# A change to a kernel

A Trainium2 kernel in raw Bass. Each change is traced through the code before it is run; then its result is given, and at the end why.

## The inputs

From the reference program:

~~~python
D_MODEL = 1024
BATCH = 1
SEQ = 256
DEPTH = 2
D_FF = 2816
GDN_HEADS = 8
GDN_DK = 128
GDN_DV = 128
CONV_K = 4
CHUNK = 64
MLA_HEADS = 8
Q_LORA = 384
KV_LORA = 256
QK_NOPE = 128
QK_ROPE = 64
V_HEAD = 128
ROPE_THETA = 10000.0
Q_BLOCK = 128
EPS = 1e-6
N_MOD = 9
GDN_QK = GDN_HEADS * GDN_DK
GDN_V = GDN_HEADS * GDN_DV
GDN_CONV_C = 2 * GDN_QK + GDN_V
MLA_QK = QK_NOPE + QK_ROPE
IN_SIZES = (GDN_CONV_C, GDN_V, GDN_HEADS, GDN_HEADS, Q_LORA, KV_LORA, QK_ROPE, D_MODEL, D_MODEL)
N_IN = GDN_CONV_C + GDN_V + 2 * GDN_HEADS + Q_LORA + KV_LORA + QK_ROPE + 2 * D_MODEL
MEM_LEN = 256
RMS_EPS = 1e-6
NEG_INF = -1e30
FOX_HEAD_DIM = 64
FOX_HEADS = (D_MODEL // 2) // FOX_HEAD_DIM
DIFF_QK_DIM = 64
DIFF_V_DIM = 2 * DIFF_QK_DIM
DIFF_HEADS = (D_MODEL // 2) // DIFF_V_DIM
ATTN_IN_WIDTH = 3 * FOX_HEADS * FOX_HEAD_DIM + FOX_HEADS + DIFF_HEADS * (4 * DIFF_QK_DIM + DIFF_V_DIM)
MLSTM_HEADS = 4
MLSTM_V_DIM = D_MODEL // MLSTM_HEADS
MLSTM_QK_DIM = MLSTM_V_DIM // 2
def setup_inputs(seed=0):
    out = dict(first_inputs(seed))
    for name, value in second_inputs(seed + 1).items():
        if name != "x":
            out[name + "_2"] = value
    return out
def setup_inputs(seed=0):
    import zlib
    import numpy as np
    out = dict(_drawn_inputs(seed))
    spreads = {}
    factors = {'mla_q_lat_gain': 7.07,
     'mla_kv_lat_gain': 3.098,
     'mla_q_norm': 7.186,
     'mla_k_norm': 7.267,
     'mix_norm_2': 4.035,
     'xattn_norm_2': 8.0,
     'mem_norm_2': 8.0,
     'ffn_norm_2': 4.45,
     'diff_lq2_2': 4.779,
     'diff_lk2_2': 8.0,
     'diff_subln_2': 7.915,
     'mlstm_b_i_2': 8.0,
     'mlstm_head_norm_2': 8.0,
     'ffn_conv_b_2': 4.237,
     'final_norm_2': 2.812}
    for name, (base, spread) in spreads.items():
        noise = np.random.default_rng([zlib.crc32(name.encode()), seed]).standard_normal(out[name].shape)
        drawn = base * np.exp(spread * noise) if base else spread * noise
        out[name] = __import__('jax').numpy.asarray(drawn.astype(out[name].dtype))
    for name, factor in factors.items():
        out[name] = (out[name] * factor).astype(out[name].dtype)
    return out
~~~

## The kernel

This version passes the check below. Parts that the changes do not touch are left out, as marked.

~~~python
from contextlib import ExitStack
import math
import numpy as np
import concourse.bass as bass
from concourse import mybir
F32 = mybir.dt.float32
I32 = mybir.dt.int32
ALU = mybir.AluOpType
ACT = mybir.ActivationFunctionType
AXX = mybir.AxisListType.X
P = 128
T = 256
D = 1024
KD = D // P
DEPTH = 2
DFF = 2816
NF = DFF // P
EPS = 1e-6
RING = 5
AHEAD = 3
CONV_QUICK = (4, 7, 10, 13, 16)
# ... lines 22 to 27 stand in the diff
MH = 8
FH = 8
DH = 4
LH = 4
XH = 4
# ... lines 33 to 46 left out
SLABS_1 = 33 + 16 + 3 + 8 + 4 + 3 + 2 + 4 + 4 + 33
SLABS_2 = 2 * (9 + 4 + 4 + 16 + 33)
# ... lines 49 to 86 left out
    at, out = 0, {}
# ... lines 88 to 108 left out
def build(nc, wstream, astream, crow, xT, memT, pos, par1, par2, pars, const, outT):
    ctx = ExitStack()
    with ctx:
# ... lines 112 to 130 left out
        std = sb("std", [P, T])
        ms = sb("ms", [P, T])
# ... lines 133 to 136 left out
        arena = sb("arena", [P, 26200])
        psum = ctx.enter_context(nc.psum_tensor("psum", [P, 8, 512], F32))
# ... lines 139 to 150 left out
        def S(name, j=0):
            a = CS[name][0] + j
            return psm[:, a:a + 1]
        def area(at, *shape):
            n = int(np.prod(shape))
            v = arena[:, at:at + n]
            if len(shape) == 1:
                return v
            names = "abcd"[:len(shape)]
            kw = {m: s for m, s in zip(names, shape)}
            return v.rearrange(f"p ({' '.join(names)}) -> p {' '.join(names)}", **kw)
        hidden = area(0, NF, T)
        gate4 = area(6144, 4, T)
# ... lines 164 to 170 left out
        up_tokens = area(20992, 4, 4, P)
        out_quads = area(0, 12, P)
        out_tokens = area(6144, 4, 4, P)
        out_sums = area(14336, 2, 4, 4, P)
        fox_quads = area(16896, 12, P)
        fox_sums = area(18432, 2, 4, 4, P)
# ... lines 177 to 181 left out
        TMP = 14336
# ... lines 183 to 223 left out
        vd = area(10240, 2, 4, P)
        fr = area(11264, 2, T)
        memx = area(TMP + 9216, KD, T)
        h2 = aring[:, 0:2].rearrange("p a (b t) -> p (a b) t", t=T)
        og = area(4096, 8, T)
        xv = area(8192, 2, 1024)
# ... lines 230 to 238 left out
        RT = 132
# ... lines 240 to 245 left out
        def bank(b, n=1, w=512):
            return psum[:, b:b + n, 0:w]
        slab_used = sem("slab_used")
# ... lines 249 to 251 left out
        operands_of_dve = sem("operands_of_dve")
        inputs_for_act = sem("inputs_for_act")
        operands_of_act = sem("operands_of_act")
        functions_for_dve = sem("functions_for_dve")
        sems = dict(operands_of_act=operands_of_act, functions_for_dve=functions_for_dve, operands_of_dve=operands_of_dve, inputs_for_act=inputs_for_act)
        landed = [sem(f"slab_landed{s}") for s in range(RING)]
# ... lines 258 to 260 left out
        early_landed = [sem(f"early_slab_landed{n}") for n in range(EARLY - RING)]
# ... lines 262 to 277 left out
        out_summed = sem("out_summed")
# ... lines 279 to 295 left out
        def col(at, b, n=1):
            return small[:, at + b:at + b + n]
        def heads_plan(kind):
# ... lines 299 to 317 left out
            if kind == "mlstm":
                for i in range(LH):
                    u.append(dict(maps=[([qa[:, i]], [qa[:, 4 + i]])],
                                  v=[[xv[:, t, i * 256 + j * P:i * 256 + (j + 1) * P] for j in range(2)]
                                     for t in range(2)], out=[h[:, 2 * i], h[:, 2 * i + 1]],
                                  causal=True, kind=kind, start=True, stop=True))
            if kind == "mem":
                for i in range(XH):
                    u.append(dict(maps=[([xq[:, 2 * i], xq[:, 2 * i + 1]], [xk[:, 2 * i], xk[:, 2 * i + 1]])],
# ... lines 327 to 335 left out
            if kind == "fox":
                return 6 + j // 2 % 2
            if kind == "diff":
                return 6 if j < DH - 1 else 7
            return 6 + j % 2
# ... lines 341 to 349 stand in the diff
        first_down += [DEPTH * SLABS_1 + (layer + 1) * (SLABS_2 // 2) - 11 for layer in range(DEPTH)]
        quarter_sums = dict(M1=(0, 0), M2=(0, 2), M6=(0, 1), M5=(2, 0), M7=(2, 1), M3=(1, 0), M4=(3, 0))
        up_banks = dict(M1=(0, 0), M2=(0, 2), M6=(0, 1), M5=(1, 1), M7=(1, 2), M3=(1, 0), M4=(0, 3))
        quick_up = [SLABS_1 - 33, SLABS_1, 2 * SLABS_1 - 33]
        block = ctx.enter_context(nc.Block())
        @block.sync
        def _(sp):
# ... lines 357 to 359 left out
            for k in range(EARLY):
# ... lines 361 to 364 left out
                if k < RING:
                    sp.dma_start(ring[:, k], wstream[k]).then_inc(landed[k], 16)
                else:
                    sp.dma_start(early_slabs[:, k - RING], wstream[k]).then_inc(early_landed[k - RING], 16)
            b = HEAD + AHEAD
            for i in range(EARLY, SLABS):
# ... lines 371 to 381 left out
                sp.wait_ge(slab_used, i - RING + 1)
                sp.dma_start(ring[:, i % RING], wstream[i]).then_inc(landed[i % RING], 16)
# ... lines 384 to 388 left out
        def _(pool):
# ... lines 390 to 393 left out
            def weight_sums(first, s):
                i = first + s
                w = ring[:, i % RING].rearrange("p (a t) -> p a t", a=4)
                new = up_sums[:, s % 2].rearrange("p a u t -> p a (u t)")
                pool.wait_ge(landed[i % RING], landing(i))
                pool.wait_ge(slab_used, max(i - 1, first))
                nc.gpsimd.tensor_tensor(new[:, 0], w[:, 2], w[:, 3], ALU.add)
                nc.gpsimd.tensor_tensor(new[:, 1], w[:, 0], w[:, 2], ALU.subtract).then_inc(first_sums, 1)
# ... lines 402 to 420 left out
            for layer, n in ((0, FH), (1, LH)):
                pool.wait_ge(forgets_ready, layer + 1)
                pool.dma_start(forgets[layer, 0:n], fr[0:n, 0]).then_inc(forgets_out, 16)
# ... lines 424 to 428 left out
        def _(pe):
            cnt = Count()
            at = [0]
            quick_slabs = [0]
            def slab_wait(i):
                pe.wait_ge(landed[i % RING], landing(i))
            def tile_at(slot, t, n=P):
                return ring[:, slot, t * P:t * P + n]
            def fresh():
                pe.wait_ge(bank_free, cnt.value("bank_free"))
# ... lines 439 to 445 stand in the diff
                mm = block_products(at[0] % RING, quick_sums(quick, job), quick_bank(quick, job), rhs,
                                    lambda: pe.wait_ge(out_summed, ready), out_tokens)
                mm.then_inc(slab_used, 1)
                at[0] += 1
            def linear(nt, kt, rhs, event=None, tps=TPS, burst=False, after={}, hold=None, late=None, quick=()):
                pe.wait_ge(bank_free, cnt.value("bank_free", 0 if late is None else -1))
                left = nt * kt
                t = 0
                job = 0
                for n in range(nt):
                    if n // 2 in quick:
                        if n % 2 == 0:
                            if job >= 3:
                                pe.wait_ge(bank_free, cnt.value("bank_free", job - 2))
                            quick_slab(job, rhs, quick)
                            left -= TPS
                            job += 1
                        if n in after:
                            after[n]()
                        continue
                    if n % 2 == 0:
                        if job >= 3 and not burst:
                            pe.wait_ge(bank_free, cnt.value("bank_free", job - 2))
                        job += 1
                    out = psum[:, (job - 1) % 4, (n % 2) * T:(n % 2 + 1) * T]
                    for k in range(kt):
                        if event and n == 0:
                            pe.wait_ge(sems[event], cnt.next(event))
                        if n == 0 and k == late:
                            fresh()
                        if n == 0 and k == hold:
                            pe.wait_ge(operands_of_dve, cnt.next("operands_of_dve"))
                        if t == 0:
                            slab_wait(at[0])
                        mm = pe.matmul(out, lhsT=tile_at(at[0] % RING, t), rhs=rhs(k), start=k == 0,
                                       stop=k == kt - 1)
                        t += 1
                        left -= 1
                        if t == tps or left == 0:
                            mm.then_inc(slab_used, 1)
                            at[0] += 1
                            t = 0
                    if n in after:
                        after[n]()
                cnt.seen["bank_free"] += job
            def gate_products(cols):
                slot = at[0] % RING
# ... lines 493 to 495 left out
                for k in range(KD):
                    g = k % groups
                    mm = pe.matmul(psum[cols * g:cols * g + cols, 0, 0:T], lhsT=tile_at(slot, k, cols), rhs=h[:, k],
# ... lines 499 to 502 left out
            def first_slab(v, where):
                slot = at[0] % RING
                slab_wait(at[0])
                pe.wait_ge(bank_free, cnt.value("bank_free", -1))
                for some in ((0, 1, 2, 3, 4, 5), (6, 7)):
                    for n in range(2):
                        for k in some:
                            if n == 0:
                                pe.wait_ge(operands_of_dve, cnt.next("operands_of_dve"))
                            mm = pe.matmul(psum[:, 4 + n, 0:T + 1], lhsT=tile_at(slot, where(n, k)), rhs=v[:, k],
                                           start=k == 0, stop=k == KD - 1)
                        if n == 0 and some[0] == 0:
# ... lines 515 to 521 stand in the diff
                    for m in range(4):
                        x1, x2, t = rhs(2 * m), rhs(2 * m + 1), tokens[:, m]
                        w, v = dict(M1=(tile_at(slot, m), x1[:, 0:P]),
                                    M2=(tile_at(slot, 4 + m), x2[:, 0:P]),
                                    M3=(new[:, 3, m], x2[:, P:T]),
                                    M4=(tile_at(slot, 12 + m), t[:, 3]),
# ... lines 528 to 533 stand in the diff
            def conv_pairs(layer, rhs, event, after):
                cnt.seen[event] += KD
                for s in range(NF):
                    slot = at[0] % RING
                    slab_wait(at[0])
# ... lines 539 to 542 left out
                    if s in CONV_QUICK:
                        if CONV_QUICK.index(s):
                            pe.wait_ge(bank_free, cnt.value("bank_free", CONV_QUICK[CONV_QUICK.index(s) - 1] + 1))
                        nth = len(CONV_QUICK) * layer + CONV_QUICK.index(s) + 1
                        mm = block_products(slot, up_sums[:, nth % 2], 4, rhs, lambda: pe.wait_ge(conv_sums, nth))
                    else:
                        for n in range(2):
                            for k in range(KD):
                                if s == 0 and n == 0:
                                    pe.wait_ge(sems[event], cnt.value(event, k + 1 - KD))
                                mm = pe.matmul(psum[:, s % 4, n * T:(n + 1) * T],
                                               lhsT=tile_at(slot, 8 * n + 4 * (k % 2) + k // 2), rhs=rhs(k),
# ... lines 555 to 560 left out
            def early_pairs():
                for k in range(KD):
# ... lines 563 to 566 left out
                    else:
                        pe.wait_ge(early_landed[k - RING], 16)
# ... lines 569 to 598 left out
            def quick_pairs(rhs, event):
# ... lines 600 to 602 left out
                for s in range(1, NF):
                    slot = at[0] % RING
                    new = up_sums[:, s % 2]
# ... lines 606 to 612 left out
                    if s == 1:
                        for n in range(2):
                            for m in range(4):
                                for a in range(2):
                                    if n == 0:
                                        pe.wait_ge(sems[event], cnt.value(event, 2 * m + a + 1 - KD))
# ... lines 619 to 621 left out
                    else:
                        for name, (bk, c) in up_banks.items():
# ... lines 624 to 628 left out
                            for m in range(4):
                                x1, x2, t = rhs(2 * m), rhs(2 * m + 1), up_tokens[:, m]
                                w, v = dict(M1=(tile_at(slot, m), x1[:, 0:P]),
                                            M2=(tile_at(slot, 4 + m), x2[:, 0:P]),
                                            M3=(new[:, 3, m], x2[:, P:T]),
                                            M4=(tile_at(slot, 12 + m), t[:, 3]),
                                            M5=(new[:, 0, m], t[:, 0]),
                                            M6=(new[:, 2, m], t[:, 1]),
                                            M7=(new[:, 1, m], t[:, 2]))[name]
                                mm = pe.matmul(out, lhsT=w, rhs=v, start=m == 0 and name in ("M1", "M5"),
                                               stop=m == 3, skip_group_check=True)
                    mm.then_inc(slab_used, 1)
                    at[0] += 1
                cnt.seen["bank_free"] += NF
            def tokens_out(nslab, lhs):
# ... lines 644 to 649 stand in the diff
                                           lhsT=lhs(k)[:, t * P:(t + 1) * P],
                                           rhs=ring[:, at[0] % RING, k * T:(k + 1) * T], start=k == 0,
                                           stop=k == KD - 1)
                    mm.then_inc(slab_used, 1)
                    at[0] += 1
                cnt.seen["bank_free"] += nslab
            def down():
                first = at[0]
                rounds = first_down.index(first)
                units = [(p, m) for p in range(KD // 2) for m in range(NF // 2)]
                for j in range(11):
                    slot = at[0] % RING
                    new = down_sums[:, j % 2]
# ... lines 663 to 703 left out
            def norm():
# ... lines 705 to 709 left out
            def token_roots():
# ... lines 711 to 714 left out
            def memory_filler():
# ... lines 716 to 718 left out
                def fill(kind, tiles):
                    for f in range(done[0], done[0] + tiles):
                        job, a, k = f // TPS, f // KD % 2, f % KD
                        slot = (first + job) % RING
# ... lines 723 to 746 left out
            def spread_roots(bank, groups=range(4), width=2 * T, event=products_for_dve):
# ... lines 748 to 751 left out
                mm.then_inc(event, 1)
# ... lines 753 to 1077 left out
            for layer in range(DEPTH):
# ... lines 1079 to 1086 left out
                linear(20, KD, lambda k: h[:, k], event="operands_of_act",
                       after={7: latent_norms, 9: decay_columns, 15: lambda: sum_heads(sq)})
# ... lines 1089 to 1097 left out
            def fox_token_roots():
                pe.wait_ge(bank_free, cnt.value("bank_free", FOX_QUICK[-1] + 1))
                token_roots()
            linear(16, KD, lambda k: h[:, k], event="operands_of_dve", after={1: norm, 9: norm_memory, 13: fox_token_roots},
                   quick=FOX_QUICK)
# ... lines 1103 to 1105 left out
            for t in range(2):
                mm = pe.transpose(psum[:, 5, t * P:(t + 1) * P], fr[:, 0, t * P:(t + 1) * P], ident)
# ... lines 1108 to 1116 left out
            early(OUT_EARLY[1])
            sum_heads(sq[:, 0:4], width=T)
            early(OUT_EARLY[2])
            roots_ready()
            spread_roots(4, width=T)
# ... lines 1122 to 1128 stand in the diff
            for t in range(2):
                mm = pe.transpose(psum[:, 5, t * P:(t + 1) * P], fr[:, 1, t * P:(t + 1) * P], ident)
            mm.then_inc(products_for_dve, 1)
            fresh()
            fill = memory_filler()
# ... lines 1134 to 1143 left out
            linear(8, KD, lambda k: h[:, k], event="operands_of_dve", quick=OUT_QUICK)
            cross(1)
            norm()
            assert at[0] == SLABS, at[0]
        @block.scalar
        def _(act):
# ... lines 1150 to 1153 left out
            def norm(kt, shift=None, dst=None, squared=False, std=std[:]):
# ... lines 1155 to 1160 left out
                E(std, psum[:, 7, 0:T], ACT.Ln, bias=epsc[:, 0:1], scale=1.0 / (kt * P)).then_inc(functions_for_dve, 1)
                act.drain()
                E(std, std, ACT.Exp, scale=-0.5).then_inc(functions_for_dve, 1)
# ... lines 1164 to 1184 left out
            def early_swiglu_gate():
                for s in range(NF):
# ... lines 1187 to 1192 left out
                    E(gate4[:, s % 4], psum[:, s if s < EARLY else s % 4, 0:T], ACT.Silu).then_inc(functions_for_dve, 1)
# ... lines 1194 to 1201 left out
            def memory_evacuator(layer):
                first = DEPTH * SLABS_1 + layer * (SLABS_2 // 2) + 9 + 4
                done = [0]
                def evacuate(kind, tiles):
                    before = done[0] // TPS
                    done[0] += tiles
                    for job in range(before, done[0] // TPS):
                        act.wait_ge(slab_used, first + job + 1)
                        bank = psum[:, memory_bank(kind, job)].rearrange("p (a t) -> p a t", a=2)
                        n = 2 * (job % 4)
                        dst = xk[:, n:n + 2] if job < 4 else xvm[:, :, n * P:n * P + T]
                        E(dst, bank, ACT.Identity).then_inc(memory_moved, 1)
# ... lines 1214 to 1224 left out
            def in_place(dst, func, event="functions_for_dve", scale=1.0, bias=0.0):
                act.wait_ge(inputs_for_act, cnt.next("inputs_for_act"))
                E(dst, dst, func, scale=scale, bias=bias).then_inc(sems[event], 1)
            def first_gate():
                act.wait_ge(inputs_for_act, cnt.next("inputs_for_act"))
                cnt.next("slab_used")
                E(gate4[:, 0], gate4[:, 0], ACT.Silu, bias=col(FIRST, 0)).then_inc(functions_for_dve, 1)
            def quick_swiglu_gate():
# ... lines 1233 to 1235 left out
                E(gate4[:, 2], psum[:, 2, 0:T], ACT.Silu).then_inc(functions_for_dve, 1)
# ... lines 1237 to 1241 left out
            def mixer(layer):
# ... lines 1243 to 1305 left out
                for g in range(2):
# ... lines 1307 to 1313 left out
                    def take(dst, bank, rows):
                        act.wait_ge(products_for_act, cnt.next("products_for_act"))
                        E(dst, blocks_of(bank, rows), ACT.Identity).then_inc(operands_of_act, 1)
# ... lines 1317 to 1338 left out
                for n, event in enumerate((operands_of_act, functions_for_dve)):
                    act.wait_ge(products_for_act, cnt.next("products_for_act"))
                    E(rs8[:, 4 * n:4 * n + 4].rearrange("p (b a) t -> p b (a t)", a=2), psum[:, 4:6, :], ACT.Identity
                      ).then_inc(event, 1)
# ... lines 1343 to 1380 left out
            def memory_attention():
# ... lines 1382 to 1388 left out
                def turned(i):
# ... lines 1390 to 1439 left out
            E(col(LAM, 0, 2), col(LAM, 0, 2), ACT.Exp).then_inc(functions_for_dve, 1)
# ... lines 1441 to 1461 left out
        def _(dve):
            cnt = Count()
            V = nc.vector
            D = dve.drain
            TS, TT, STT = V.tensor_scalar, V.tensor_tensor, V.scalar_tensor_tensor
# ... lines 1467 to 1487 left out
            def norm(src, kt, gain, dst, shifted=True):
# ... lines 1489 to 1504 left out
            def token_roots():
                dve.wait_ge(products_for_dve, cnt.next("products_for_dve"))
                V.tensor_copy(col(RT, 0, 2), psum[:, 5, 0:P + 1:P])
                D()
            def jobs(nt, kt, tps=TPS, per=2, first=0):
                for j in range((nt + per - 1) // per):
                    n = min(per, nt - per * j)
                    last = (per * j + n) * kt - 1
                    dve.wait_ge(slab_used, cnt.value("slab_used", last // tps + 1))
# ... lines 1514 to 1522 stand in the diff
                D()
                TT(new[:, 2], new[:, 0], w[:, 0], ALU.subtract)
                D()
                TT(new[:, 3], w[:, 1], new[:, 2], ALU.subtract).then_inc(out_summed, 1)
            def quick_ahead(first, src, quick):
# ... lines 1528 to 1536 stand in the diff
                        c = 4 + 4 * (quick.index(job) % 2)
                        pb = psum[:, at + 1].rearrange("p (a t) -> p a t", a=4)
                        D()
                        add_products(c, psum[:, at], pb[:, 0:2], pb[:, 1:3], lambda: None, turned)
                        TT(turned[:, c + 2], turned[:, 2], psum[:, at, 3 * P:], ALU.subtract)
                        D()
                        b = turned[:, c:c + 4].rearrange("p (a u) t -> p a (u t)", a=2)
                    yield n0, n, b
                    if job + 2 in quick[1:]:
                        out_weight_sums(first, job + 2, quick)
            def copy_out(nt, kt, dst, tps=TPS):
                for n0, n, b in jobs(nt, kt, tps):
                    V.tensor_copy(dst(n0, n), b).then_inc(bank_free, 1)
            def halves():
                for j in range(4):
# ... lines 1552 to 1555 left out
                    yield 2 * j, 2, psum[:, j].rearrange("p (a t) -> p a t", a=2)
# ... lines 1557 to 1588 left out
            def token_sums(src, dst, m, n):
                v = src[:, 2 * m:2 * m + 2 * n].rearrange("p (m j) (l t) -> p m j l t", j=2, l=2)
                t = dst[:, m:m + n]
                TT(t[:, :, 0], v[:, :, 0, 1], v[:, :, 0, 0], ALU.subtract)
                TT(t[:, :, 2], v[:, :, 1, 1], v[:, :, 0, 1], ALU.subtract)
                D()
                TT(t[:, :, 1], v[:, :, 1, 1], t[:, :, 0], ALU.subtract)
                D()
                return TT(t[:, :, 3], t[:, :, 1], v[:, :, 1, 0], ALU.subtract)
            def weight_sums(first, j):
                i = first + j
                w = ring[:, i % RING].rearrange("p (a t) -> p a t", a=4)
                new = down_sums[:, j % 2].rearrange("p a u t -> p a (u t)")
                dve.wait_ge(landed[i % RING], landing(i))
# ... lines 1603 to 1605 left out
                TT(new[:, 1], w[:, 0], w[:, 2], ALU.subtract).then_inc(weights_summed, 1)
                D()
                TT(new[:, 2], new[:, 0], w[:, 0], ALU.subtract).then_inc(weights_summed, 1)
                D()
                TT(new[:, 3], w[:, 1], new[:, 2], ALU.subtract).then_inc(weights_summed, 1)
            def before_down(s, first):
# ... lines 1612 to 1617 left out
                if s == NF - 1:
                    D()
                    token_sums(hidden, down_tokens, s // 2, 1).then_inc(weights_summed, 1)
            def add_products(c, low, middle, high, wait, quads=quads):
                u2, u43, m1 = quads[:, 0:1], quads[:, 1:3], quads[:, 3:4]
                V.tensor_copy(quads[:, 3], low[:, 0:P])
                D()
                TT(quads[:, 0:c + 1:c], m1.broadcast_to((P, 2, P)),
                   low[:, P:3 * P].rearrange("p (a t) -> p a t", a=2), ALU.add)
                D()
                wait()
                TT(u43, u2.broadcast_to((P, 2, P)), high, ALU.add)
                D()
                wait()
                return TT(quads[:, c + 1:c + 4:2], u43, middle, ALU.add)
            def quick_swiglu(first, turn=None):
                rounds = quick_up.index(first)
                def second_weight_sums(s):
                    w = ring[:, (first + s) % RING].rearrange("p (a t) -> p a t", a=4)
                    new = up_sums[:, s % 2].rearrange("p a u t -> p a (u t)")
                    dve.wait_ge(first_sums, 20 * rounds + s - 1)
                    TT(new[:, 2], new[:, 0], w[:, 0], ALU.subtract).then_inc(second_sums, 1)
                    D()
                    TT(new[:, 3], w[:, 1], new[:, 2], ALU.subtract).then_inc(second_sums, 1)
                first_pair([gate4[:, 0], hidden[:, 0]]).then_inc(bank_free, 1)
# ... lines 1643 to 1645 left out
                token_sums(h, up_tokens, 0, 4).then_inc(second_sums, 1)
                first_hidden()
                for s in range(1, NF):
                    if s == 1:
                        cnt.next("slab_used")
                        dve.wait_ge(functions_for_dve, cnt.next("functions_for_dve"))
                        TT(hidden[:, 1], gate4[:, 2], psum[:, 2, T:2 * T], ALU.mult).then_inc(bank_free, 1)
# ... lines 1653 to 1658 left out
                    pb = psum[:, b + 1].rearrange("p (a t) -> p a t", a=4)
                    D()
                    add_products(c, psum[:, b], pb[:, 0:2], pb[:, 1:3], lambda: None).then_inc(inputs_for_act, 1)
                    TT(quads[:, c + 2], quads[:, 2], psum[:, b, 3 * P:], ALU.subtract).then_inc(bank_free, 1)
# ... lines 1663 to 1672 left out
            def down(gcol, turn=None, scaled_to=None, gain=None):
# ... lines 1674 to 1681 left out
                for j in range(11):
                    if j + 2 < 11:
                        weight_sums(first, j + 2)
                    if j in (2, 5, 8, 10):
# ... lines 1686 to 1694 left out
                        TT(quads[:, 6], quads[:, 2], psum[:, b + 3, 0:P], ALU.subtract).then_inc(bank_free, 1)
# ... lines 1696 to 1774 left out
            def swiglu(turn):
                first_pair([gate4[:, 0], hidden[:, 0]]).then_inc(bank_free, 1)
# ... lines 1777 to 1779 left out
                for s in range(1, NF):
                    dve.wait_ge(functions_for_dve, cnt.next("functions_for_dve"))
                    cnt.next("slab_used")
                    TT(hidden[:, s], gate4[:, s % 4], psum[:, s % 4, T:2 * T], ALU.mult).then_inc(bank_free, 1)
# ... lines 1784 to 1808 left out
            def conv_taps(dst, src, taps):
                nt = len(taps)
# ... lines 1811 to 1831 left out
            def attention(kind, scale, evacuate=None, tiles=()):
                units = heads_plan(kind)
                n = len(units)
                def stage(i):
# ... lines 1836 to 1862 left out
                    if kind == "fox":
# ... lines 1864 to 1866 left out
                        TT(nmx, f, mx, ALU.subtract).then_inc(inputs_for_act, 1)
                    elif kind == "mlstm":
# ... lines 1869 to 1871 left out
                        TT(col(EM, b * 2, 2), nmx, f, ALU.subtract).then_inc(inputs_for_act, 1)
# ... lines 1873 to 1985 left out
            def refine_roots(width=2 * T):
# ... lines 1987 to 1990 left out
                STT(out=r, in0=m, scalar=1.5, in1=r, op0=ALU.add, op1=ALU.mult).then_inc(operands_of_dve, 1)
# ... lines 1992 to 1999 left out
            def mixer_inputs(layer):
# ... lines 2001 to 2015 left out
                for c in range(2):
                    V.tensor_tensor_scan(out=ba[:, 0, c * P:(c + 1) * P], data0=ones, data1=ba[:, 1, c * P:(c + 1) * P],
                                         initial=0.0, op0=ALU.mult, op1=ALU.add)
# ... lines 2019 to 2051 left out
            def delta_rule(layer):
# ... lines 2053 to 2063 left out
                for g in range(2):
# ... lines 2065 to 2087 left out
                    TT(TTI, I8, EBS[0], ALU.subtract).then_inc(operands_of_dve, 1)
# ... lines 2089 to 2205 left out
            def cross(layer):
# ... lines 2207 to 2209 left out
                for n0, n, b in quick_jobs(first, OUT_QUICK):
                    TT(xq[:, n0:n0 + n], b, both(std[:]), ALU.mult).then_inc(bank_free, 1)
# ... lines 2212 to 2214 left out
            def conv_ffn(layer):
                root_of_mean(KD * P)
                first = DEPTH * SLABS_1 + (layer + 1) * (SLABS_2 // 2) - 33
                def sums_ahead(q):
                    i = first + q
                    w = ring[:, i % RING].rearrange("p (a t) -> p a t", a=4)
                    nth = len(CONV_QUICK) * layer + CONV_QUICK.index(q) + 1
                    new = up_sums[:, nth % 2].rearrange("p a u t -> p a (u t)")
                    dve.wait_ge(landed[i % RING], landing(i))
# ... lines 2224 to 2228 left out
                    TT(new[:, 3], w[:, 1], new[:, 2], ALU.subtract).then_inc(conv_sums, 1)
                for s in range(NF):
                    dve.wait_ge(slab_used, cnt.next("slab_used"))
                    if s in CONV_QUICK:
                        pb = psum[:, 5].rearrange("p (a t) -> p a t", a=4)
                        add_products(8, psum[:, 4], pb[:, 0:2], pb[:, 1:3], lambda: None)
                        TT(quads[:, 10], quads[:, 2], psum[:, 4, 3 * P:], ALU.subtract).then_inc(bank_free, 1)
# ... lines 2236 to 2340 left out
            for n0, n, b in quick_jobs(DEPTH * SLABS_1, FOX_QUICK, 17):
                if n0 < 8:
                    TT(qa[:, n0:n0 + n], b, both(std[:]), ALU.mult).then_inc(bank_free, 1)
                elif n0 < 16:
                    keys = kf[:, n0 - 8:n0 - 6] if n0 < 12 else kd[:, n0 - 12:n0 - 10]
                    TT(keys, b, both(std[:]), ALU.mult).then_inc(bank_free, 1)
                else:
                    parts = sq[0:32, 0:4]
                    V.memset(fr[:, 0], 0.0)
# ... lines 2350 to 2357 left out
                    TT(fr[0:32, 0], parts[:, 0], std[0:32], ALU.mult)
                    D()
                    TS(fr[:, 0], fr[:, 0], S("fox_bf"), None, ALU.add)
                if n0 == 4:
                    square_memory()
                if n0 == 12:
# ... lines 2364 to 2379 stand in the diff
                        a, b = CS[f"lq{i + 1}"][0], CS[f"lk{i + 1}"][0]
                        TT(ms[:, 64 * i:64 * i + 64], psm[:, a:a + 64], psm[:, b:b + 64], ALU.mult)
                    V.memset(std[:], 1.0)
                    TS(col(SUBLN, 0), S("subln"), 1.0 - LAMBDA_INIT, None, ALU.mult)
                    D()
                    V.tensor_reduce(col(LAM, 0, 2), ms[:, 0:128].rearrange("p (i d) -> p i d", i=2), AXX, ALU.add)
                    D().then_inc(inputs_for_act, 1)
                if n0 == 2:
                    dve.wait_ge(functions_for_dve, cnt.next("functions_for_dve"))
                    STT(out=fr[:, 0], in0=fr[:, 0], scalar=0.0, in1=fr[:, 1], op0=ALU.min, op1=ALU.subtract)
                    D()
                    V.tensor_tensor_scan(out=fr[:, 1], data0=std[:], data1=fr[:, 0], initial=0.0, op0=ALU.mult,
                                         op1=ALU.add)
                    D()
                    V.tensor_copy(fr[:, 0], fr[:, 1]).then_inc(operands_of_dve, 1)
                    D().then_inc(forgets_ready, 1)
                if n0 == 4:
                    dve.wait_ge(functions_for_dve, cnt.next("functions_for_dve"))
                    TT(col(LAM, 2), col(LAM, 0), col(LAM, 1), ALU.subtract)
                    D()
                    TS(col(LAM, 2), col(LAM, 2), LAMBDA_INIT, None, ALU.add)
# ... lines 2401 to 2410 left out
            refine_roots(T)
            STT(out=d4, in0=d4, scalar=col(SUBLN, 0), in1=spread_of(4, T), op0=ALU.mult, op1=ALU.mult
                ).then_inc(operands_of_dve, 1)
            cnt.seen["slab_used"] += 8
            residual(KD, None, scaled_to=h2, gain=lambda k: L2(0, "xattn", k), steps=halves())
# ... lines 2416 to 2425 stand in the diff
                    parts = sq[0:64, 0]
                    V.memset(fr, 0.0)
                    V.tensor_copy(parts, b[64:P, 0])
                    D()
                    TT(parts, parts, b[0:64, 0], ALU.add).then_inc(bank_free, 1)
                    D()
                    TT(fr[0:32, 0], parts[0:32], std[0:32], ALU.mult)
                    TT(fr[0:32, 1], parts[32:64], std[32:64], ALU.mult)
                    D()
                    TS(fr[:, 0], fr[:, 0], S("b_i"), None, ALU.add)
                    TS(fr[:, 1], fr[:, 1], S("b_f"), None, ALU.add)
            D()
# ... lines 2438 to 2446 stand in the diff
                    STT(out=gate4[:, 0], in0=fr[:, 1], scalar=0.0, in1=ms[:], op0=ALU.min, op1=ALU.subtract)
                    V.memset(std[:], 1.0)
                    D()
                    V.tensor_tensor_scan(out=fr[:, 1], data0=std[:], data1=gate4[:, 0], initial=0.0, op0=ALU.mult,
                                         op1=ALU.add)
                    D()
                    TT(fr[:, 0], fr[:, 0], fr[:, 1], ALU.subtract).then_inc(operands_of_dve, 1)
                    D().then_inc(forgets_ready, 1)
            dve.wait_ge(products_for_dve, cnt.next("products_for_dve"))
            V.tensor_copy(small[:, FC:FC + 16].rearrange("p (t e) -> p t e", t=2),
                          psum[:, 5, 0:T].rearrange("p (t e) -> p t e", t=2)[:, :, 0:8])
# ... lines 2458 to 2463 left out
            for k in range(KD):
                scaled(h[:, k], h[:, k], S("head", k), og[:, k])
# ... lines 2466 to 2472 left out
            first = DEPTH * SLABS_1 + SLABS_2 - 45
            quick_ahead(first, h, OUT_QUICK)
# ... lines 2475 to 2479 left out
            for a in range(2):
                v = h[:, 4 * a:4 * a + 4]
                TT(v, v, both(std[:], 4), ALU.mult).then_inc(result_ready, 1)
def weight_tiles(w):
    w = np.asarray(w)
    k, n = w.shape
    full = -(-n // P) * P
    if full != n:
        w = np.concatenate([w, np.zeros((k, full - n), w.dtype)], 1)
    return w.reshape(k // P, P, full // P, P).transpose(2, 0, 1, 3)
def narrow_groups(*groups):
    out = np.zeros((D, P), np.float32)
    for at, a in zip((0, 32, 64), groups):
        out[:, at:at + a.shape[1]] = a
    return out
def slabs_of(*parts, tps=TPS):
    tiles = np.concatenate([p.reshape(-1, P, P) for p in parts])
    n = -(-len(tiles) // tps)
    full = np.zeros((n, TPS, P, P), tiles.dtype)
    for s in range(n):
        part = tiles[s * tps:(s + 1) * tps]
        full[s, :len(part)] = part
    return full.transpose(0, 2, 1, 3).reshape(n, P, TPS * P)
# ... lines 2503 to 2508 stand in the diff
def quarter_pair_slabs(a, b):
    t = np.stack([weight_tiles(a), weight_tiles(b)], 1)
    return slabs_of(t.reshape(NF, 2, KD // 2, 2, P, P).swapaxes(2, 3))
def quarter_slabs(w):
    t = weight_tiles(w)
    n, k = t.shape[:2]
    units = t.reshape(n // 2, 2, k // 2, 2, P, P).transpose(0, 2, 1, 3, 4, 5).reshape(-1, 4, P, P)
    return slabs_of(units.reshape(-1, 4, 4, P, P).swapaxes(1, 2))
def halved_slabs(w):
    t = weight_tiles(w)
    return np.concatenate([slabs_of(t[:, 0:4]), slabs_of(t[:, 4:8])])
def token_slabs(w, per=T):
    w = np.asarray(w)
    k, n = w.shape
    return w.reshape(k // P, P, n // per, per).transpose(2, 1, 0, 3).reshape(n // per, P, k // P * per)
def cols(v):
    v = np.asarray(v).reshape(-1)
    return v.reshape(-1, P).T
def head_col(v):
    v = np.asarray(v).reshape(-1)
    return np.concatenate([v, np.zeros(P - len(v), v.dtype)])[:, None]
def lay_out(i):
    w, ada = [], []
    par1, par2 = [], []
    for l in range(DEPTH):
# ... lines 2534 to 2542 left out
        at = np.cumsum([0, 3072, 1024, 8, 8, 384, 256, 64, 1024, 1024])
# ... lines 2544 to 2550 left out
        w.append(slabs_of(weight_tiles(ku[:, :, :P].reshape(256, -1))))
        w.append(fills[13:15])
        w.append(slabs_of(weight_tiles(qu[:, :, :P].reshape(384, -1)), weight_tiles(qu[:, :, P:].reshape(384, -1)),
                          tps=12))
        w.append(token_slabs(ku[:, :, P:].reshape(256, -1), per=1024))
        w.append(fills[15:])
        w.append(slabs_of(weight_tiles(i["w_branch_a"][l])))
        w.append(block_slabs(slabs_of(weight_tiles(i["w_branch_b"][l])), OUT_QUICK))
        w.append(block_slabs(slabs_of(weight_tiles(i["w_out"][l])), LAST_QUICK))
        w.append(quarter_pair_slabs(i["ffn2_w1"][l], i["ffn2_w3"][l]))
        w.append(quarter_slabs(i["ffn2_w2"][l]))
        qn, kn = np.asarray(i["mla_q_norm"][l]), np.asarray(i["mla_k_norm"][l])
        par1.append(np.concatenate([
# ... lines 2564 to 2566 left out
            cols(qn[:P]), cols(np.concatenate([qn[P:], qn[P:]])),
            cols(kn[:P]), cols(np.concatenate([kn[P:], kn[P:]]))], 1))
    for l in range(DEPTH):
        if l == 0:
            win = np.asarray(i["attn_w_in_2"][0])
# ... lines 2572 to 2585 stand in the diff
        w.append(token_slabs(wkv[:, D:]))
        w.append(halved_slabs(out) if l == 0 else block_slabs(slabs_of(weight_tiles(out)), OUT_QUICK))
        w.append(block_slabs(slabs_of(weight_tiles(i["xattn_wq_2"][l])), OUT_QUICK))
        w.append(block_slabs(slabs_of(weight_tiles(i["xattn_wo_2"][l])), OUT_QUICK))
        up = np.asarray(i["ffn_w_up_2"][l])
        w.append(quarter_pair_slabs(up[:, :DFF], up[:, DFF:]))
        w.append(quarter_slabs(i["ffn_w_down_2"][l]))
        par2.append(np.concatenate([cols(i["mix_norm_2"][l]), cols(i["xattn_norm_2"][l]), cols(i["mem_norm_2"][l]),
                                    cols(i["ffn_norm_2"][l]), cols(i["ffn_conv_w_2"][l]), cols(i["ffn_conv_b_2"][l])], 1))
    stream = np.concatenate(w)
    assert stream.shape == (SLABS, P, TPS * P), stream.shape
    def spread(v):
        return np.broadcast_to(np.asarray(v).reshape(1, -1), (P, np.asarray(v).size))
    pars = np.concatenate([
# ... lines 2600 to 2603 left out
    def act_layout(v):
        return np.asarray(v)[0].reshape(T, KD, P).transpose(2, 1, 0)
    return dict(wstream=stream, astream=np.concatenate(ada), crow=np.asarray(i["c"]).reshape(1, D), xT=act_layout(i["x"]), memT=act_layout(i["mem_2"]),
                pos=np.asarray(i["positions"]).reshape(1, T).astype(np.int32), par1=np.stack(par1),
                par2=np.stack(par2), pars=pars, const=constants())
def constants():
# ... lines 2610 to 2615 left out
    for s in range(7):
        b = 2 << s
        new = (i[:, None] // b == i[None, :] // b) & (i[None, :] % b >= b // 2) & (i[:, None] % b < b // 2)
# ... lines 2619 to 2643 left out
~~~

## The check

Each version is built for the chip and then run in the instruction-level simulator with its race detector on. The run must end, and the outputs must be finite and agree with the reference within bounds. A version can fail by a data race, a semaphore race, a deadlock, NaN or inf, wrong values, a read of memory that it has not written, or a refusal by the build. The simulator fills memory that was never written with NaN and refuses most reads of bytes that still belong to an earlier tile. The race detector takes semaphore waits and drains, with what follows from them, as order. Queue order serves between TensorE's matmuls and transposes, except in the row-tile case below; on another engine it does not order a compute instruction's write after an earlier compute instruction's read, whatever the distance. It also counts as data races, when nothing orders them, two engines on one PSUM bank and 32-partition quadrant, reads included; two matmuls from different row tiles of one tiling mode into one bank and quadrant; and two Pool instructions in which different Q7 cores both read or both write the same 16 partitions, the cores being counted from each operand's start partition. A wait on an engine's compute instruction covers its earlier compute instructions. Most reads of SBUF or PSUM bytes last written under another tensor's name are refused, padding included.

## Change 1, to the kernel above

~~~diff
--- before.py
+++ after.py
@@ -22,6 +22,8 @@
 OUT_QUICK = (1, 2)
 LAST_QUICK = (1,)
 FOX_QUICK = (1, 3, 5)
+GATES_QUICK = (5, 7)
+TOKENS_QUICK = (1, 2)
 TPS = 16
 NEG = -1e30
 GH = 8
@@ -341,9 +343,11 @@
         def weights_of(kind, i, m=0):
             return LB[:, i % 2, i // 2 % 2 if kind == "fox" else m]
         def quick_bank(quick, job):
-            return 1 if quick == OUT_QUICK and job == 2 else 4
+            return 6 if quick == GATES_QUICK else 1 if quick == OUT_QUICK and job == 2 else 4
+        def token_bank(job):
+            return 4 if job == 1 else 6
         def quick_sums(quick, job):
-            return (fox_sums if quick == FOX_QUICK else out_sums)[:, quick.index(job) % 2]
+            return (fox_sums if quick in (FOX_QUICK, GATES_QUICK) else out_sums)[:, quick.index(job) % 2]
         def memory_bank(kind, job):
             return 7 if kind == "diff" or job == 0 else 1 + 2 * (job % 2)
         first_down = [layer * SLABS_1 + n for layer in range(DEPTH) for n in (22, SLABS_1 - 11)]
@@ -439,7 +443,7 @@
             def quick_slab(job, rhs, quick):
                 slab_wait(at[0])
                 nth = quick.index(job)
-                if nth >= 1 and quick == FOX_QUICK:
+                if nth >= 1 and quick in (FOX_QUICK, GATES_QUICK):
                     pe.wait_ge(bank_free, cnt.value("bank_free", quick[nth - 1] + 1))
                 quick_slabs[0] += 1
                 ready = quick_slabs[0]
@@ -515,7 +519,7 @@
                             norm()
                 mm.then_inc(slab_used, 1)
                 at[0] += 1
-            def block_products(slot, new, bank, rhs, sums_ready, tokens=up_tokens):
+            def block_products(slot, new, bank, rhs, sums_ready, tokens=up_tokens, by_token=False):
                 for name, (bk, c) in up_banks.items():
                     if name == "M6":
                         sums_ready()
@@ -528,6 +532,8 @@
                                     M5=(new[:, 0, m], t[:, 0]),
                                     M6=(new[:, 2, m], t[:, 1]),
                                     M7=(new[:, 1, m], t[:, 2]))[name]
+                        if by_token:
+                            w, v = v, w
                         mm = pe.matmul(psum[:, bank + bk, c * P:(c + 1) * P], lhsT=w, rhs=v,
                                        start=m == 0 and name in ("M1", "M5"), stop=m == 3, skip_group_check=True)
                 return mm
@@ -644,6 +650,14 @@
                 for j in range(nslab):
                     slab_wait(at[0])
                     pe.wait_ge(bank_free, cnt.value("bank_free", j - 3))
+                    if j in TOKENS_QUICK:
+                        quick_slabs[0] += 1
+                        ready = quick_slabs[0]
+                        mm = block_products(at[0] % RING, fox_sums[:, TOKENS_QUICK.index(j)], token_bank(j), lhs,
+                                            lambda: pe.wait_ge(out_summed, ready), out_tokens, by_token=True)
+                        mm.then_inc(slab_used, 1)
+                        at[0] += 1
+                        continue
                     for t in range(2):
                         for k in range(KD):
                             mm = pe.matmul(psum[:, (j + 1) % 4, t * T:(t + 1) * T],
@@ -1122,7 +1136,8 @@
             early(OUT_EARLY[3])
             late()
             cross(0)
-            linear(16, KD, lambda k: h[:, k], event="operands_of_dve", after={1: norm, 13: token_roots})
+            linear(16, KD, lambda k: h[:, k], event="operands_of_dve", after={1: norm, 13: token_roots},
+                   quick=GATES_QUICK)
             gate_products(64)
             tokens_out(4, lambda k: h[:, k])
             pe.wait_ge(operands_of_dve, cnt.next("operands_of_dve"))
@@ -1514,9 +1529,10 @@
                     yield per * j, n, psum[:, (first + j) % 4, 0:n * T].rearrange("p (a t) -> p a t", a=n)
                 cnt.seen["slab_used"] += (nt * kt + tps - 1) // tps
             def out_weight_sums(first, job, quick):
-                i = first + job
+                block_weight_sums(first + job, quick_sums(quick, job))
+            def block_weight_sums(i, dst):
                 w = ring[:, i % RING].rearrange("p (a t) -> p a t", a=4)
-                new = quick_sums(quick, job).rearrange("p a u t -> p a (u t)")
+                new = dst.rearrange("p a u t -> p a (u t)")
                 dve.wait_ge(landed[i % RING], landing(i))
                 TT(new[:, 0], w[:, 2], w[:, 3], ALU.add)
                 TT(new[:, 1], w[:, 0], w[:, 2], ALU.subtract)
@@ -1528,9 +1544,25 @@
                 D()
                 token_sums(src, out_tokens, 0, 4)
                 out_weight_sums(first, quick[0], quick)
-            def quick_jobs(first, quick, nt=8):
-                turned = fox_quads if quick == FOX_QUICK else out_quads
-                for n0, n, b in jobs(nt, KD):
+            def token_jobs(first):
+                for job in TOKENS_QUICK:
+                    block_weight_sums(first + job, fox_sums[:, TOKENS_QUICK.index(job)])
+                for n0, n, b in jobs(8, KD, first=1):
+                    job = n0 // 2
+                    if job in TOKENS_QUICK:
+                        at = token_bank(job)
+                        c = 4 + 4 * TOKENS_QUICK.index(job)
+                        pb = psum[:, at + 1].rearrange("p (a t) -> p a t", a=4)
+                        D()
+                        add_products(c, psum[:, at], pb[:, 0:2], pb[:, 1:3], lambda: None, fox_quads)
+                        TT(fox_quads[:, c + 2], fox_quads[:, 2], psum[:, at, 3 * P:], ALU.subtract)
+                        D()
+                        yield n0, fox_quads[:, c:c + 4].rearrange("p (a u) t -> p u a t", a=2)
+                    else:
+                        yield n0, b.rearrange("p u (a t) -> p u a t", a=2)
+            def quick_jobs(first, quick, nt=8, n_from=0):
+                turned = fox_quads if quick in (FOX_QUICK, GATES_QUICK) else out_quads
+                for n0, n, b in ((n_from + n0, n, b) for n0, n, b in jobs(nt, KD)):
                     job = n0 // 2
                     if job in quick:
                         at = quick_bank(quick, job)
@@ -2364,16 +2396,15 @@
                     scale_memory()
             D().then_inc(inputs_for_act, 1)
             token_roots()
-            for n0, n, b in jobs(8, KD, first=1):
+            for n0, b in token_jobs(DEPTH * SLABS_1 + 9):
                 for t in range(2):
                     r = col(RT, t)
                     if n0 < 4:
                         for e in range(2):
                             last = TS(va[:, t, 2 * n0 + e:2 * n0 + 4:2, 64 * e:64 * e + 64],
-                                      b[:, t].rearrange("p (i e d) -> p i e d", i=2, e=2)[:, :, e], r, None, ALU.mult)
+                                      b[:, t, :, 64 * e:64 * e + 64], r, None, ALU.mult)
                     else:
-                        last = TS(vd[:, t, n0 - 4:n0 - 2], b[:, t].rearrange("p (i d) -> p i d", i=2), r, None,
-                                  ALU.mult)
+                        last = TS(vd[:, t, n0 - 4:n0 - 2], b[:, t], r, None, ALU.mult)
                 last.then_inc(bank_free, 1)
                 if n0 == 0:
                     for i in range(2):
@@ -2416,10 +2447,14 @@
             cross(0)
             conv_ffn(0)
             down(None, scaled_to=h, gain=lambda k: L2(1, "mix", k))
+            second = DEPTH * SLABS_1 + SLABS_2 // 2
+            D()
+            token_sums(h, out_tokens, 0, 4)
             root_of_mean(KD * P)
             D().then_inc(operands_of_dve, 1)
             conv_layer(4, lambda j, n: S("mconv", 8 * j + n), qkv, root=std[:])
-            for n0, n, b in ((n0 + 8, n, b) for n0, n, b in jobs(9, KD)):
+            out_weight_sums(second, GATES_QUICK[0], GATES_QUICK)
+            for n0, n, b in quick_jobs(second, GATES_QUICK, 9, 8):
                 if n0 < 16:
                     TT(og[:, n0 - 8:n0 - 6], b, both(std[:]), ALU.mult).then_inc(bank_free, 1)
                 else:
@@ -2438,9 +2473,10 @@
             D().then_inc(inputs_for_act, 1)
             D().then_inc(inputs_for_act, 1)
             token_roots()
-            for n0, n, b in jobs(8, KD, first=1):
+            for n0, b in token_jobs(second + 9):
                 for t in range(2):
-                    last = TS(xv[:, t, n0 * P:n0 * P + T], b[:, t], col(RT, t), None, ALU.mult)
+                    last = TS(xv[:, t, n0 * P:n0 * P + T].rearrange("p (a t) -> p a t", a=2), b[:, t], col(RT, t), None,
+                              ALU.mult)
                 last.then_inc(bank_free, 1)
                 if n0 == 2:
                     dve.wait_ge(functions_for_dve, cnt.next("functions_for_dve", 4 + 2))
@@ -2503,6 +2539,10 @@
 def block_slabs(slabs, quick):
     for j in quick:
         slabs[j] = slabs[j].reshape(P, 2, KD // 2, 2, P).swapaxes(2, 3).reshape(P, TPS * P)
+    return slabs
+def token_block_slabs(slabs, quick):
+    for j in quick:
+        slabs[j] = slabs[j].reshape(P, KD // 2, 2, 2, P).transpose(0, 3, 2, 1, 4).reshape(P, TPS * P)
     return slabs
 def pair_slabs(a, b):
     return slabs_of(np.stack([weight_tiles(a), weight_tiles(b)], 1))
@@ -2572,14 +2612,14 @@
             at = np.cumsum([0, 512, 512, 512, 8, 512, 512, 512])
             fq, fk, fv, ff, dq, dk, dv = (win[:, at[n]:at[n + 1]] for n in range(7))
             w.append(block_slabs(slabs_of(*[weight_tiles(t) for t in (fq, dq, fk, dk, ff)]), FOX_QUICK))
-            w.append(token_slabs(np.concatenate([fv, dv], 1)))
+            w.append(token_block_slabs(token_slabs(np.concatenate([fv, dv], 1)), TOKENS_QUICK))
             out = i["attn_w_out_2"][0]
         else:
             win = np.asarray(i["mlstm_w_in_2"][0])
             at = np.cumsum([0, 1024, 1024, 4, 4, 1024])
             qk, v, ig, fg, og = (win[:, at[n]:at[n + 1]] for n in range(5))
-            w.append(slabs_of(*[weight_tiles(t) for t in (qk, og, narrow_groups(ig, fg))]))
-            w.append(token_slabs(v))
+            w.append(block_slabs(slabs_of(*[weight_tiles(t) for t in (qk, og, narrow_groups(ig, fg))]), GATES_QUICK))
+            w.append(token_block_slabs(token_slabs(v), TOKENS_QUICK))
             out = i["mlstm_w_out_2"][0]
         wkv = np.asarray(i["xattn_wkv_2"][l])
         w.append(slabs_of(weight_tiles(wkv[:, :D])))
~~~

### Trace

1. The hunks, in order.
- Constants GATES_QUICK=(5,7) and TOKENS_QUICK=(1,2).
- `quick_bank` gives 6 for gates. `token_bank` gives 4 for job 1 and 6 for job 2. `quick_sums` uses `fox_sums` for gates.
- `quick_slab` gains a bank_free wait for gates.
- `block_products` gains `by_token`, which swaps lhsT and rhs.
- `tokens_out` runs jobs 1 and 2 as block products on `out_tokens`, waiting on out_summed.
- The second `linear(16...)` gets GATES_QUICK.
- DVE: `block_weight_sums` is split out. `token_jobs` is new, with `fox_quads` and `fox_sums`. `quick_jobs` gets `n_from`.
- The fox value loop takes 4-D views.
- The mlstm layer gains `token_sums(h, out_tokens, 0, 4)`, a weight sum and `quick_jobs(second, GATES_QUICK, 9, 8)`.
- The mlstm value loop uses `token_jobs(second + 9)`.
- Host: `token_block_slabs` is added, and the slab layouts follow.

2. Is the swapped product algebraically right? Swapping `w, v` turns W.T @ X into X.T @ W, so each M becomes its transpose. The quads, ordered (a feature half, u token half), are viewed as `"p (a u) t -> p u a t"`, giving token half first, as the consumers index with `b[:, t]`. Host side: token slabs are (k, per) with k=(m,j) and per=(a,128). `transpose(0, 3, 2, 1, 4)` gives (a,j,m), the same order that `block_slabs` gives. Values agree.

3. Are the shapes legal? For fox, `b[:, t, :, 64*e:64*e+64]` is [P,2,64], and va's slice `2*n0+e:2*n0+4:2` has two entries. For mlstm, xv's 256 columns are viewed as (2,128) against `b[:, t]` of [P,2,128]. Both match. Each `out` of 128 columns stays inside one bank.

4. Do job numbers line up for gates? `conv_layer(4...)` takes jobs 0 to 3. `jobs(9, KD)` yields n0=0,2,4,6,8, and n_from=8 makes these 8 to 16, so job=4,5,6,7,8. Plain jobs 4, 6 and 8 sit in banks 0, 2 and 0, as PE has them. Job 5 triggers `job + 2 in quick[1:]`, which writes the sums for 7 into fox_sums[:,1]. The ready counts advance by one per quick slab in the same order on PE and DVE.

5. Can the early weight sums deadlock? Slab second+5 is loaded once slab_used reaches second+1, and DVE has already passed four jobs before these sums. In `token_jobs`, the sums for job 2 need slab second+11, loaded at slab_used second+7, which is past before the gate slab is consumed. No cycle.

6. Do gates collide in banks 6 and 7? ACT's `norm` reads `psum[:, 7, 0:T]` into std. Job 5 on PE waits bank_free for job 3, and DVE frees conv jobs with that root. M5, the first bank 7 write, comes after M6's out_summed wait, which follows conv_layer in DVE order. The token roots go to bank 5, outside 6 and 7. Job 7 waits `quick[nth - 1] + 1` = 6 frees, so job 5's banks have been read.

7. Do the tokens collide? Job 1 uses banks 4 and 5. DVE reads roots from bank 5 before `block_weight_sums`, and M5 comes after M6's wait on those sums. Job 2's M1 writes bank 6 after bank_free at -1, which covers gates job 7 and of the gate slabs leaves only the narrow gate product pending. The two jobs use different bank pairs, and sums 0 and 1 are separate. Closed.

8. Who else owns the bytes of `out_tokens` while PE still reads them? `out_tokens = area(6144, 4, 4, P)` covers arena 6144 to 8191. og covers 4096 to 6143 and xv 8192 to 10239, so neither overlaps. vd starts at 10240 and fr at 11264. But `gate4 = area(6144, 4, T)` begins at the same column. Element (m=0, u=0) is 6144 to 6271, and (0,1) is 6272 to 6399. Together they are exactly `gate4[:, 0]`.

9. Does anything write gate4[:, 0] inside the mlstm token loop? Under `if n0 == 2:`, after the functions wait, DVE runs `STT(out=gate4[:, 0], in0=fr[:, 1], ...)`. n0=2 is job 1. The next job, 2, is in TOKENS_QUICK, so PE reads `t[:, 1]` for M6 and `t[:, 0]` for M5 with m=0 from those columns. Before the change, `tokens_out` read only h and the weight ring, so this overlap is new.

10. Is the write ordered after PE's job 2 reads? Before it, DVE has waited slab_used only through job 1, by `jobs`' per-job wait. The functions wait concerns ACT's gate functions, whose inputs were released before `token_roots()`; the ACT lines are left out, but nothing printed ties them to slab second+11. On PE, job 2 needs `cnt.value("bank_free", -1)`, the landed slab and out_summed, all satisfied before the n0=2 body. Neither side waits for the other. DVE's job 2 wait on slab_used comes only in the next generator step, after the STT. PE may still be reading, or may read the overwritten values. No drain on DVE covers PE.

11. Does fox have the same overlap? Its n0=2 branch writes fr[:,0] and fr[:,1] at 11264 and up, and n0=4 writes small columns. The va placement is left out. No printed write lands in 6144 to 8191 during that loop.

12. Does the scratch use of `fox_quads` add a hazard? It covers 16896 to 18431 and fox_sums 18432 to 22527, so they are disjoint. Jobs 1 and 2 take c=4 and c=8, the reused low quads are on DVE behind `D()`, and the last TT is drained before the yield.

13. Weighing: layouts, counts and banks close. The mlstm gate scratch overwrites the token sums that job 2's matmuls still need, with no wait between. The race detector should report a DVE write against a TensorE read of SBUF whatever the timing. Wrong values could follow on some schedules, but the race should be met first.

Verdict before the run: it fails with a data race (chance of passing: 5 in 100).

### Result

The version failed with a data race.

~~~text
RaceCondition: Single-core race (core 0)
WRITE(arena) without proper synchronization with prior op READ(arena) which is PE instruction #8136, but this WRITE is only synchronized with PE instructions through #8123.
Prior Instruction I-10726 :  PE Matmult out=[dt.float32@psum_set+3712:[[4096, 128], [1, 128]]] in=[dt.float32@arena_set+20480:[[26200, 128], [1, 128]], dt.float32@arena_set+6144:[[26200, 128], [1, 128]]] start_tensor_calc=True stop_tensor_calc=False tile_size=(128, 128) tile_position=(0, 0) 
Current Instruction I-19082 : DVE TensorScalarPtr wait:S[functions_for_dve]>=248 out=[dt.float32@arena_set+6144:[[26200, 128], [1, 256]]] in=[dt.float32@arena_set+11520:[[26200, 128], [1, 256]], 0, dt.float32@ms_set:[[256, 128], [1, 256]]] op0=AluOpType.min reverse0=False op1=AluOpType.subtract reverse1=False apply_transpose=False is_tensor_scalar_addr=False is_scalar_tensor_tensor=True is_tensor_tensor_scan=False negate_second_output=False 
~~~

## Trying a fix

Steps 8 to 10 found this fault. The DVE write to `arena_set+6144`, 256 columns, is the `STT` into `gate4[:, 0]`; PE instruction #8136 reads 128 columns there, while the write is synchronized only through #8123. The scratch has to leave the columns of `out_tokens`.

~~~diff
--- before.py
+++ after.py
@@ -2481,8 +2481,8 @@
                 if n0 == 2:
                     dve.wait_ge(functions_for_dve, cnt.next("functions_for_dve", 4 + 2))
-                    STT(out=gate4[:, 0], in0=fr[:, 1], scalar=0.0, in1=ms[:], op0=ALU.min, op1=ALU.subtract)
+                    STT(out=ms[:], in0=fr[:, 1], scalar=0.0, in1=ms[:], op0=ALU.min, op1=ALU.subtract)
                     V.memset(std[:], 1.0)
                     D()
-                    V.tensor_tensor_scan(out=fr[:, 1], data0=std[:], data1=gate4[:, 0], initial=0.0, op0=ALU.mult,
+                    V.tensor_tensor_scan(out=fr[:, 1], data0=std[:], data1=ms[:], initial=0.0, op0=ALU.mult,
                                          op1=ALU.add)
                     D()
~~~

`ms` is a separate tensor of the same width, and the `STT` already reads it after the functions wait, so writing it back in place takes no new space. The scan reads it behind the existing `D()`, and another drain follows. No semaphore count changes. The risk is a left-out reader or ACT access that still needs the old `ms`, or a second fault later in the mlstm layer. Both look less likely than a pass. Chance of passing: 84 in 100.

The patched version passed the check.

The run confirms that no reported race or wrong value is left in the simulator; the patched version was not run on a chip. The patch cures the fault: the gate logarithms stay in `ms`, and both token block jobs remain. It adds no wait. It gives up the old contents of `ms` after the `STT`, which the passing run shows nothing checked to need. The try said that the scratch has to leave the columns of `out_tokens`, which is too strict. The old place could also be kept if the write waited for job 2's slab release, for instance by moving the block to `n0 == 4`, where the wait of `jobs` covers it (not run).

## Why change 1 failed

DVE must wait for the matmuls that read a column before it overwrites it; a `slab_used` count through the previous job does not cover the job in flight. In the passing kernel `tokens_out` read only `h` and the weight ring, so the same scratch write was harmless. The overview page of the Trainium skill calls unsynchronised concurrent access to the same memory a real hazard: a chip could feed gate scratch into M6 or M5 (not run).

The trace in hindsight. The forecast was right. Steps 8 to 10 decided it: the shared start, the write at n0=2, and `slab_used` waited only through job 1. The message also settles step 10's doubt about the left-out ACT lines: the functions wait did not cover the read. M6's m=0 read of 6272 to 6399 is unordered as well, though the message names M5. Step 6 has one false detail: before job 5, PE waits for `job - 2`, or three, releases, which are those of jobs 0 to 2 and not that of job 3. Its conclusion stands, since those are conv jobs too. Step 11 rests partly on the left-out placement of `va`. The pass of the patched version settles the doubts over banks 6 and 7 and over layout for the simulator only.

To carry over. When a change makes TensorE read a shared arena region during a loop that used to read other buffers, list every scratch write in that loop by column range. Check that each overlapping write is ordered after every matmul that still needs the old contents, including those of the job in flight and of later jobs, not just those of the previous job.
